# Retiming of weight splits, normalisation, rotary evacuation, cross-attention order and the final-norm tail in a fused retention/SGU/cross-attention/FFN step kernel

A Trainium2 kernel in Tile, reviewed for correctness before it was run.

## The reference

~~~python
import jax, jax.numpy as jnp
from jax import lax
import numpy as np
D_MODEL = 1024
BATCH = 1
SEQ = 1024
DEPTH = 1
DEC_BATCH = 8
DEC_SEQ = 4
PAST_LEN = 8192
PAGE_SIZE = 128
RET_HEADS = 4
RET_DK = D_MODEL // 8
RET_DV = 2 * RET_DK
RET_QK = RET_HEADS * RET_DK
RET_V = RET_HEADS * RET_DV
RET_CHUNK = 128
ROPE_BASE = 10000.0
SG_GROUPS = 4
SG_GW = D_MODEL // 8
SG_W = SG_GROUPS * SG_GW
SG_CHUNK = 128
X_HEADS = 4
X_DH = D_MODEL // 8
X_W = X_HEADS * X_DH
MEM_LEN = 256
N_BRANCH = 3
D_FF = 2816
CONV_W = 3
EPS = 1e-6
IN_WIDTHS = (RET_QK, RET_QK, RET_V, RET_V, SG_W, SG_W, X_W, N_BRANCH * D_MODEL)
IN_COLS = sum(IN_WIDTHS)
kernel_name = "retention_sgu_memxattn_convffn_step"
F32 = jnp.float32
def _rmsnorm(x, g):
    xf = x.astype(F32)
    y = xf * lax.rsqrt(jnp.mean(xf * xf, axis=-1, keepdims=True) + EPS)
    return (y * g.astype(F32)).astype(x.dtype)
def _stdnorm(xf):
    mu = jnp.mean(xf, axis=-1, keepdims=True)
    var = jnp.mean(jnp.square(xf - mu), axis=-1, keepdims=True)
    return (xf - mu) * lax.rsqrt(var + EPS)
def _rope(x, pos):
    d = x.shape[-1]
    inv = ROPE_BASE ** (-jnp.arange(0, d, 2, dtype=F32) / d)
    ang = pos.astype(F32)[:, None] * inv[None, :]
    cos = jnp.cos(ang)[None, :, None, :]
    sin = jnp.sin(ang)[None, :, None, :]
    x1, x2 = x[..., : d // 2], x[..., d // 2:]
    return jnp.concatenate([x1 * cos - x2 * sin, x1 * sin + x2 * cos], axis=-1)
def _retention_chunk(S, qkv, lg):
    q, k, v = qkv
    C = q.shape[1]
    n = jnp.arange(C, dtype=F32)
    diff = n[:, None] - n[None, :]
    causal = diff >= 0
    dmat = jnp.where(causal[None], jnp.exp(jnp.where(causal, diff, 0.0)[None] * lg[:, None, None]), 0.0)
    scores = jnp.einsum('bchd,bshd->bhcs', q, k) * dmat[None]
    inner = jnp.einsum('bhcs,bshe->bche', scores, v)
    q_decay = jnp.exp((n + 1.0)[:, None] * lg[None, :])
    cross = jnp.einsum('bchd,bhde->bche', q, S) * q_decay[None, :, :, None]
    k_decay = jnp.exp((C - 1.0 - n)[:, None] * lg[None, :])
    S_new = jnp.exp(C * lg)[None, :, None, None] * S + jnp.einsum('bchd,bche->bhde', k * k_decay[None, :, :, None], v)
    return S_new, inner + cross
def _retention_branch(q, k, v, g, pos, S0, gn_g, chunk):
    B, L = q.shape[:2]
    lg = jnp.log1p(-jnp.exp2(-5.0 - jnp.arange(RET_HEADS, dtype=F32)))
    qh = _rope(q.astype(F32).reshape(B, L, RET_HEADS, RET_DK), pos)
    kh = _rope(k.astype(F32).reshape(B, L, RET_HEADS, RET_DK), pos) * (RET_DK ** -0.5)
    vh = v.astype(F32).reshape(B, L, RET_HEADS, RET_DV)
    nc = L // chunk
    to_chunks = lambda t: jnp.swapaxes(t.reshape(B, nc, chunk, *t.shape[2:]), 0, 1)
    S_fin, o = lax.scan(lambda S, c: _retention_chunk(S, c, lg), S0.astype(F32),
                        (to_chunks(qh), to_chunks(kh), to_chunks(vh)))
    o = jnp.swapaxes(o, 0, 1).reshape(B, L, RET_HEADS, RET_DV)
    o = _stdnorm(o) * gn_g.astype(F32)
    out = jax.nn.silu(g.astype(F32)) * o.reshape(B, L, RET_V)
    return out.astype(q.dtype), S_fin
def _sgu_branch(u, v, ln_g, ws, bs):
    B, L, _ = u.shape
    C = min(SG_CHUNK, L)
    nc = L // C
    vn = _stdnorm(v.astype(F32)) * ln_g.astype(F32)
    vg = vn.reshape(B, nc, C, SG_GROUPS, SG_GW)
    w = jnp.tril(ws[:, :C, :C].astype(F32))
    bias = jnp.swapaxes(bs[:, :C].astype(F32), 0, 1)
    mixed = jnp.einsum('gts,bnsgc->bntgc', w, vg) + bias[None, None, :, :, None]
    out = u.astype(F32) * mixed.reshape(B, L, SG_W)
    return out.astype(u.dtype), vn.astype(u.dtype)
def _mem_kv(mem, g, w):
    B, M, _ = mem.shape
    kv = _rmsnorm(mem, g) @ w
    k, v = jnp.split(kv, 2, axis=-1)
    return k.reshape(B, M, X_HEADS, X_DH), v.reshape(B, M, X_HEADS, X_DH)
def _xattn(q, mk, mv):
    B, L, _ = q.shape
    qh = q.astype(F32).reshape(B, L, X_HEADS, X_DH)
    s = jnp.einsum('blhd,bmhd->bhlm', qh, mk.astype(F32)) * (X_DH ** -0.5)
    p = jax.nn.softmax(s, axis=-1)
    o = jnp.einsum('bhlm,bmhd->blhd', p, mv.astype(F32))
    return o.reshape(B, L, X_W).astype(q.dtype)
def _mixer_block(x, pos, S0, mk, mv, norm_g, w_in, b_gate, ret_gn_g, sg_ln_g, sg_ws, sg_bs,
                 w_br_ret, w_br_sg, w_br_x, w_o, ret_chunk):
    B, L, _ = x.shape
    h = _rmsnorm(x, norm_g)
    p = h @ w_in
    cuts = np.cumsum(IN_WIDTHS)[:-1].tolist()
    q, k, v, g, su, sv, xq, gt = jnp.split(p, cuts, axis=-1)
    o_ret, S_new = _retention_branch(q, k, v, g, pos, S0, ret_gn_g, ret_chunk)
    o_sg, v_rows = _sgu_branch(jax.nn.gelu(su), jax.nn.gelu(sv), sg_ln_g, sg_ws, sg_bs)
    o_x = _xattn(xq, mk, mv)
    g_ret, g_sg, g_x = jnp.split(jax.nn.sigmoid(gt + b_gate), N_BRANCH, axis=-1)
    merged = g_ret * (o_ret @ w_br_ret) + g_sg * (o_sg @ w_br_sg) + g_x * (o_x @ w_br_x)
    return x + merged @ w_o, S_new, v_rows
def _ffn_block(x, prev, norm_g, w_up, conv_w, conv_b, w_down):
    L = x.shape[1]
    z = _rmsnorm(x, norm_g) @ w_up
    zp = jnp.concatenate([prev.astype(z.dtype), z], axis=1)
    zc = conv_b + sum(conv_w[j] * zp[:, j:j + L] for j in range(CONV_W))
    a, b = jnp.split(zc, 2, axis=-1)
    return x + (jax.nn.gelu(a) * b) @ w_down, zp[:, L:]
def setup_inputs(seed: int = 0) -> dict:
    key = jax.random.key(seed)
    ks = jax.random.split(key, 32)
    nrm = lambda i, shape, s: jax.random.normal(ks[i], shape, F32) * s
    return {
        "x_prompt": nrm(0, (BATCH, SEQ, D_MODEL), 1.0),
        "x_sample": nrm(1, (DEC_BATCH, DEC_SEQ, D_MODEL), 1.0),
        "mem_prompt": nrm(2, (BATCH, MEM_LEN, D_MODEL), 1.0),
        "state_ret": nrm(3, (DEPTH, DEC_BATCH, RET_HEADS, RET_DK, RET_DV), 0.1),
        "state_conv": nrm(4, (DEPTH, DEC_BATCH, CONV_W - 1, 2 * D_FF), 1.0),
        "cache_mem_k": nrm(5, (DEPTH, DEC_BATCH, MEM_LEN, X_HEADS, X_DH), 1.0),
        "cache_mem_v": nrm(6, (DEPTH, DEC_BATCH, MEM_LEN, X_HEADS, X_DH), 1.0),
        "norm_mix_g": 1.0 + nrm(7, (DEPTH, D_MODEL), 0.02),
        "w_in": nrm(8, (DEPTH, D_MODEL, IN_COLS), D_MODEL ** -0.5),
        "b_gate": nrm(9, (DEPTH, N_BRANCH * D_MODEL), 0.01),
        "ret_gn_g": 1.0 + nrm(10, (DEPTH, RET_HEADS, RET_DV), 0.02),
        "sg_ln_g": 1.0 + nrm(11, (DEPTH, SG_W), 0.02),
        "sg_ws": nrm(12, (DEPTH, SG_GROUPS, SG_CHUNK, SG_CHUNK), SG_CHUNK ** -0.5),
        "sg_bs": 1.0 + nrm(13, (DEPTH, SG_GROUPS, SG_CHUNK), 0.01),
        "mem_norm_g": 1.0 + nrm(14, (DEPTH, D_MODEL), 0.02),
        "w_mem_kv": nrm(15, (DEPTH, D_MODEL, 2 * X_W), D_MODEL ** -0.5),
        "w_br_ret": nrm(16, (DEPTH, RET_V, D_MODEL), RET_V ** -0.5),
        "w_br_sg": nrm(17, (DEPTH, SG_W, D_MODEL), SG_W ** -0.5),
        "w_br_x": nrm(18, (DEPTH, X_W, D_MODEL), X_W ** -0.5),
        "w_o": nrm(19, (DEPTH, D_MODEL, D_MODEL), D_MODEL ** -0.5),
        "norm_ffn_g": 1.0 + nrm(20, (DEPTH, D_MODEL), 0.02),
        "w_up": nrm(21, (DEPTH, D_MODEL, 2 * D_FF), D_MODEL ** -0.5),
        "conv_w": nrm(22, (DEPTH, CONV_W, 2 * D_FF), CONV_W ** -0.5),
        "conv_b": nrm(23, (DEPTH, 2 * D_FF), 0.01),
        "w_down": nrm(24, (DEPTH, D_FF, D_MODEL), D_FF ** -0.5),
        "norm_final_g": 1.0 + nrm(25, (D_MODEL,), 0.02),
    }
def reference(x_prompt, x_sample, mem_prompt, state_ret, state_conv, cache_mem_k, cache_mem_v,
              norm_mix_g, w_in, b_gate, ret_gn_g, sg_ln_g, sg_ws, sg_bs, mem_norm_g, w_mem_kv,
              w_br_ret, w_br_sg, w_br_x, w_o, norm_ffn_g, w_up, conv_w, conv_b, w_down, norm_final_g):
    Bp, Lp, _ = x_prompt.shape
    Bs, Ls, _ = x_sample.shape
    pos_p = jnp.arange(Lp, dtype=jnp.int32)
    pos_s = PAST_LEN + jnp.arange(Ls, dtype=jnp.int32)
    xp, xs = x_prompt, x_sample
    ret_p, conv_p, mk_p_l, mv_p_l, ret_s, conv_s, sgv_s = [], [], [], [], [], [], []
    for l in range(DEPTH):
        mk_p, mv_p = _mem_kv(mem_prompt, mem_norm_g[l], w_mem_kv[l])
        S0 = jnp.zeros((Bp, RET_HEADS, RET_DK, RET_DV), F32)
        xp, Sp, _ = _mixer_block(xp, pos_p, S0, mk_p, mv_p, norm_mix_g[l], w_in[l], b_gate[l],
                                 ret_gn_g[l], sg_ln_g[l], sg_ws[l], sg_bs[l], w_br_ret[l],
                                 w_br_sg[l], w_br_x[l], w_o[l], min(RET_CHUNK, Lp))
        c0 = jnp.zeros((Bp, CONV_W - 1, 2 * D_FF), xp.dtype)
        xp, cp = _ffn_block(xp, c0, norm_ffn_g[l], w_up[l], conv_w[l], conv_b[l], w_down[l])
        xs, Ss, vs = _mixer_block(xs, pos_s, state_ret[l], cache_mem_k[l], cache_mem_v[l],
                                  norm_mix_g[l], w_in[l], b_gate[l], ret_gn_g[l], sg_ln_g[l],
                                  sg_ws[l], sg_bs[l], w_br_ret[l], w_br_sg[l], w_br_x[l], w_o[l], Ls)
        xs, cs = _ffn_block(xs, state_conv[l], norm_ffn_g[l], w_up[l], conv_w[l], conv_b[l], w_down[l])
        ret_p.append(Sp.astype(x_prompt.dtype))
        conv_p.append(cp)
        mk_p_l.append(mk_p)
        mv_p_l.append(mv_p)
        ret_s.append(Ss.astype(x_sample.dtype))
        conv_s.append(cs)
        sgv_s.append(vs)
    y_prompt = _rmsnorm(xp, norm_final_g)
    y_sample = _rmsnorm(xs, norm_final_g)
    return (y_prompt, y_sample, jnp.stack(ret_p), jnp.stack(conv_p), jnp.stack(mk_p_l),
            jnp.stack(mv_p_l), jnp.stack(ret_s), jnp.stack(conv_s), jnp.stack(sgv_s))
_first_inputs = setup_inputs
def setup_inputs(seed=0):
    import zlib
    import numpy as np
    out = dict(_first_inputs(seed))
    spreads = {}
    factors = {'b_gate': 8.0,
     'ret_gn_g': 8.0,
     'sg_ln_g': 2.778,
     'sg_bs': 8.0,
     'mem_norm_g': 2.884,
     'norm_ffn_g': 2.883,
     'conv_b': 7.955,
     'norm_final_g': 2.804}
    for name, (base, spread) in spreads.items():
        noise = np.random.default_rng([zlib.crc32(name.encode()), seed]).standard_normal(out[name].shape)
        drawn = base * np.exp(spread * noise) if base else spread * noise
        out[name] = __import__('jax').numpy.asarray(drawn.astype(out[name].dtype))
    for name, factor in factors.items():
        out[name] = (out[name] * factor).astype(out[name].dtype)
    return out
_narrow_inputs = setup_inputs
def setup_inputs(seed=0):
    out = dict(_narrow_inputs(seed))
    wider = {'cache_mem_k': 4.81,
     'cache_mem_v': 3.77,
     'ret_gn_g': 3.99,
     'sg_ln_g': 3.12,
     'sg_bs': 6.82,
     'mem_norm_g': 3.24,
     'norm_final_g': 3.15}
    for name, times in wider.items():
        mean = out[name].mean()
        out[name] = (mean + times * (out[name] - mean)).astype(out[name].dtype)
    return out
_drawn_inputs = setup_inputs
def setup_inputs(seed=0):
    import zlib
    import numpy as np
    out = dict(_drawn_inputs(seed))
    spreads = {}
    factors = {}
    for name, (base, spread) in spreads.items():
        noise = np.random.default_rng([zlib.crc32(name.encode()), seed]).standard_normal(out[name].shape)
        drawn = base * np.exp(spread * noise) if base else spread * noise
        out[name] = __import__('jax').numpy.asarray(drawn.astype(out[name].dtype))
    for name, factor in factors.items():
        out[name] = (out[name] * factor).astype(out[name].dtype)
    return out
~~~

## The kernel before

This version passed the check below.

Parts that the change does not touch are left out, as marked.

~~~python
from collections import deque
from contextlib import ExitStack
import concourse.bass as bass
import concourse.tile as tile
from concourse import mybir
from concourse._compat import with_exitstack
F32 = mybir.dt.float32
F32R = mybir.dt.float32r
AF = mybir.ActivationFunctionType
ALU = mybir.AluOpType
AX = mybir.AxisListType
P = 128
D = 1024
TP = 1024
NSAMP = 32
T = TP + NSAMP
CH = ((0, 384), (384, 384), (768, 288))
H = 4
DK = 128
DV = 256
MEM = 256
NUP = 44
NFF = 22
EPS = 1e-6
THREE = ((0, 0), (0, 1), (1, 0))
NSLOT = 40
VNM, VMN, VBG, VGN, VNF, VFN = 0, 8, 16, 40, 48, 56
NV = 64
VCW, VCB = 16 * NUP, 19 * NUP
NHC = VCB + NUP
CDM, CQM, CDS, CKD, CEQ, CKS, CES, CKM, CED = 0, 128, 384, 512, 516, 520, 524, 528, 536
NC_ = 540
def slab_order():
# ... lines 34 to 37 left out
    o += [("su", 2), ("vm", 0, 0), ("vm", 0, 1), ("su", 3), ("vm", 1, 0), ("vm", 1, 1)]
    o += [("sv", 0, 0), ("sv", 0, 1), ("xq", 0), ("sv", 1, 0), ("sv", 1, 1)]
    o += [("xq", m) for m in range(1, 4)]
    o += [("gb", m) for m in range(8)]
    o += [("gc", m) for m in range(8)]
    o += [("ga", m) for m in range(8)]
    o += [("bs", j) for j in range(4)]
    o += [("bx", j) for j in range(4)]
    o += [("br", m) for m in range(8)]
    o += [("wo", m, s) for s in range(2) for m in range(8)]
    for j in range(NFF):
        o += [("up", j), ("up", NFF + j)]
    o += [("dn", j) for j in range(NFF)]
    return o
SLABS = slab_order()
GATE0, GATE1 = SLABS.index(("gc", 2)), SLABS.index(("bs", 0))
FAST0, FAST1 = SLABS.index(("up", 1)), SLABS.index(("dn", 0))
PAIRS = {j: (("up", j), ("up", NFF + j)) for j in range(1, NFF)}
NG = 100
GKEYS = [("gc", m) for m in range(2, 8)] + [("ga", m) for m in range(8)]
PAIRS.update({NG + i: (GKEYS[2 * i], GKEYS[2 * i + 1]) for i in range(len(GKEYS) // 2)})
HW, QW = 528, 264
HA, HB = 248, 280
LO_DVE = [k for i, k in enumerate(SLABS) if k[0] in ("km", "vm") and i % 2] + [("sv", 0, 0), ("sv", 0, 1)]
@with_exitstack
def step_kernel(ctx: ExitStack, tc: tile.TileContext, xT, memT, wslab, cst, ident_d, rope, vec, sgc, sgm, sgs,
                sret, kc, vc, hist, yT, sretp, cstate, ckT, cv, srets, sgv):
    nc = tc.nc
    cp = ctx.enter_context(tc.tile_pool(name="cp", bufs=1))
    wp = ctx.enter_context(tc.tile_pool(name="wp", bufs=1))
    sp = ctx.enter_context(tc.tile_pool(name="sp", bufs=1))
    app = ctx.enter_context(tc.tile_pool(name="app", bufs=2, space=bass.MemoryType.PSUM))
    pctx = ctx.enter_context(ExitStack())
    mpp = pctx.enter_context(tc.tile_pool(name="mpp", bufs=2, space=bass.MemoryType.PSUM))
    dp = ctx.enter_context(tc.tile_pool(name="dp", bufs=1, space=bass.MemoryType.DRAM))
    def slot(name, dt=F32, shape=None):
        return sp.tile(shape or [P, T], dt, tag="S", name=name, bufs=NSLOT)
    def small(name, shape, bufs=2):
        return cp.tile(shape, F32, tag=name, name=name, bufs=bufs)
    def mp():
        return mpp.tile([P, 3, 512], F32, tag="mp", name="mp")
    def ap():
        return app.tile([P, 512], F32, tag="ap", name="ap")
# ... lines 81 to 86 left out
    def vtt(out, a, b, op):
        nc.vector.tensor_tensor(out=out, in0=a, in1=b, op=op)
    def ptt(out, a, b, op):
        nc.gpsimd.tensor_tensor(out=out, in0=a, in1=b, op=op)
    def stt(out, a, s, b, op0, op1):
        nc.vector.scalar_tensor_tensor(out=out, in0=a, scalar=s, in1=b, op0=op0, op1=op1)
    def f(t):
        return t.bitcast(F32) if t.dtype == F32R else t
    def psv(ps):
        return [ps[:, 0:2, 0:384], ps[:, 2, 0:288]]
    def seg(t):
        return [t[:, 0:768].rearrange("p (a b) -> p a b", a=2), t[:, 768:1056]]
    raws, hil, wst = {}, {}, {"d": 0, "p": 0, "live": 0, "end": GATE0, "max": 3}
    def w_dma():
        i = wst["d"]
        if i < wst["end"] and i - wst["p"] < 2:
            t = wp.tile([P, 1024], F32, tag="wr", name="wr", bufs=2)
# ... lines 104 to 106 left out
    def w_prep():
# ... lines 108 to 111 left out
        if wst["max"] == 3:
            hi = wp.tile([P, 1024], F32R, tag="wh", name="wh", bufs=3)
            lo = wp.tile([P, 1024], F32R, tag="wl", name="wl", bufs=3)
        else:
            hi, lo = slot("whs", F32R, [P, 1024]), slot("wls", F32R, [P, 1024])
        nc.scalar.copy(out=hi, in_=raw)
        (vtt if SLABS[i] in LO_DVE else ptt)(lo, raw, f(hi), ALU.subtract)
        hil[SLABS[i]] = (hi, lo)
        wst["p"] += 1
# ... lines 121 to 130 left out
    def w_ahead():
        if wst["live"] < wst["max"] and wst["p"] < wst["end"]:
            w_prep()
    gens, side = deque(), deque()
    rate = [0.0, 0.0]
    def step():
        while gens:
# ... lines 138 to 143 left out
    wait = []
    def later(n, fn):
        wait.append([n, fn])
    def hook(w=1.0):
        for e in wait:
            e[0] -= 1
        while wait and wait[0][0] <= 0:
            wait.pop(0)[1]()
        if side:
            (side.popleft() or int)()
        rate[1] += rate[0] * w
        while rate[1] >= 1.0:
            rate[1] -= 1.0
            step()
    def drain():
        while step():
            pass
    def fm2(ka, kb, ops, order):
        ps = (mp(), mp())
        ws = [[x.rearrange("p (k c) -> p k c", c=P) for x in w_get(key)] for key in (ka, kb)]
        for e in order:
# ... lines 165 to 172 left out
            for x, y in [(t, c) for c in chunks for t in terms] if k == 0 else [(t, c) for t in terms for c in chunks]:
                (i, (a, r)), (c, (c0, w)) = x, y
                mm(ps[u][:, c, 0:w], a[:, k, :], r[:, c0:c0 + w], start=(k == 0 and i == 0),
                   stop=(k == 7 and i == 2))
            if e in ((0, 5), (1, 5)):
                w_ahead()
            hook()
        w_free(kb)
        yield ps[1]
    def fm(key, ops, kbase=0, free=True):
        hi, lo = w_get(key)
        hv = hi.rearrange("p (k c) -> p k c", c=P)
        lv = lo.rearrange("p (k c) -> p k c", c=P)
        ps = mp()
        n = len(ops)
        for k in range(n):
            rh, rl = ops[k]
            for i, (a, r) in enumerate(((hv, rh), (hv, rl), (lv, rh))):
                for c, (c0, w) in enumerate(CH):
                    mm(ps[:, c, 0:w], a[:, kbase + k, :], r[:, c0:c0 + w],
                       start=(k == 0 and i == 0), stop=(k == n - 1 and i == 2))
            if k == 0 or k == 3:
                w_ahead()
            hook()
        if free:
            w_free(key)
        return ps
    def tm(keys, ops, evac, xsum):
        ws = [w_get(k) for k in keys]
        wv = [(a.rearrange("p (k c) -> p k c", c=256), b.rearrange("p (k c) -> p k c", c=256)) for a, b in ws]
        for g in range(3):
            ps = mp()
            for s in range(2):
                wh, wl = wv[s]
                for t in range(3 * g, 3 * g + 3):
                    o = ps[:, t % 3, 0:256]
                    for j in range(4):
# ... lines 210 to 217 left out
                        ah, al = ops[k]
                        sl = slice(t * P, t * P + P)
                        mm(o, ah[:, sl], wh[:, j, :], start=(k == 0), stop=False)
                        mm(o, ah[:, sl], wl[:, j, :], start=False, stop=False)
                        mm(o, al[:, sl], wh[:, j, :], start=False, stop=(k == 7))
                    if t < 8:
                        hook()
                if g == 0 and s == 1:
                    w_ahead()
            for j in range(3):
                u = 3 * g + j
                o = ps[:, j, 0:256]
                if u == 8:
                    nc.scalar.copy(out=xsum, in_=o[32:64])
                    vtt(xsum, o[0:32], xsum, ALU.add)
                    o = xsum
                evac(u, o)
        for k in keys:
            w_free(k)
    def split(src, name, sub=ptt):
        shape = list(src.shape)
        hi = slot(name + "h", F32R, shape)
        lo = slot(name + "l", F32R, shape)
        nc.scalar.copy(out=hi, in_=src)
        sub(lo, src, f(hi), ALU.subtract)
        return hi, lo
# ... lines 244 to 254 left out
    def rstd_cols(src, w, dst, s3, fine=False, slow=False):
        hi, lo = s3[:, 0:w], s3[:, w:2 * w]
        nc.scalar.copy(out=hi, in_=src)
        vtt(lo, src, f(hi), ALU.subtract)
        yield
# ... lines 260 to 289 left out
    with tc.manual_schedule():
        vecs = cp.tile([P, NV], F32, name="vecs")
        ident = cp.tile([P, P], F32, name="ident")
        ones = cp.tile([P, P], F32R, name="ones")
        epst = cp.tile([P, 1], F32, name="epst")
        nhalf = cp.tile([P, 9], F32, name="nhalf")
        rst = cp.tile([P, T], F32, name="rst")
        rtok = cp.tile([P, 9], F32, name="rtok")
        xs = cp.tile([P, 512], F32R, name="xs")
        xr = [slot("xr") for _ in range(8)]
        raw = [wp.tile([P, 1024], F32, tag="wr", name="wr", bufs=2) for _ in range(2)]
        first = [[wp.tile([P, 1024], F32R, tag=x, name=x, bufs=3) for x in ("wh", "wl")] for _ in range(2)]
# ... lines 302 to 312 left out
        cosT = slot("cosT")
        sinT = slot("sinT")
        cB = slot("cB")
        nc.vector.memset(f(ones), 1.0)
        nc.vector.memset(nhalf, -0.5)
        warm = cp.tile([P, 9], F32, name="warm")
        act(warm, nhalf)
        nc.vector.memset(epst, EPS)
        hops = [(slot("hh", F32R), slot("hl", F32R)) for _ in range(8)]
        def w_part(i, sl):
            hi, lo = first[i]
            nc.scalar.copy(out=hi[:, sl], in_=raw[i][:, sl])
            vtt(lo[:, sl], raw[i][:, sl], f(hi[:, sl]), ALU.subtract)
        def x_part(k, sl):
            hh, hl = hops[k]
            g = vecs[:, VNM + k:VNM + k + 1]
            act(hh[:, sl], xr[k][:, sl], scale=g)
            stt(hl[:, sl], xr[k][:, sl], g, f(hh[:, sl]), ALU.mult, ALU.subtract)
        w_part(0, slice(0, P))
        x_part(0, slice(0, C1))
# ... lines 333 to 340 left out
            act(xr[k], xr[k], AF.Square)
            for a, b in {1: ((1, 0),), 3: ((3, 2), (3, 1))}.get(k, ()):
                vtt(xr[a], xr[a], xr[b], ALU.add)
        for i in range(2):
            hil[SLABS[i]] = first[i]
        wst.update(d=2, p=2, live=2)
        w_dma()
        w_dma()
        dma(cosT, rope[0])
        dma(sinT, rope[1])
        dma(ident, ident_d)
        dma(cB[:, 0:NC_], cst)
        sst = xr[7]
        nc.vector.tensor_scalar(out=vecs[:, VBG:VBG + 32], in0=vecs[:, VBG:VBG + 32], scalar1=0.5, scalar2=None,
                                op0=ALU.mult)
        YA, YB = 14, 3
        def xnorm():
            for _ in range(YA):
                yield
            for k in range(4, 8):
                act(xr[k], xr[k], AF.Square)
                for a, b in {5: ((5, 4),), 7: ((7, 6), (7, 5), (7, 3))}.get(k, ()):
                    vtt(xr[a], xr[a], xr[b], ALU.add)
                yield
            for _ in range(YB):
                yield
            yield from rstd_all(sst)
            yield
            yield
            for j in range(3):
                a = ap()
# ... lines 372 to 384 left out
                for i in range(2):
                    nc.gpsimd.tensor_copy(xs[:, 64 * k + 32 * i:64 * k + 32 * i + 32], f(hops[k][i][:, TP:T]))
            vtt(early["q"], early["q"], rst, ALU.mult)
            yield
            vtt(early["k"], early["k"], rst, ALU.mult)
            yield
            vtt(cosT, cosT, rst, ALU.mult)
            yield
            vtt(sinT, sinT, rst, ALU.mult)
            yield
        early = {}
        gens.append(xnorm())
        def rope_evac(ps, name):
            sw = slot("sw")
            out = slot(name)
            for o, i, c in zip(seg(out), psv(ps), seg(cosT)):
                vtt(o, i, c, ALU.mult)
            for (a, b) in ((0, 64), (64, 0)):
                for o, i in zip(seg(sw), psv(ps)):
                    nc.scalar.copy(out=o[a:a + 64], in_=i[b:b + 64])
            ptt(sw, sw, sinT, ALU.mult)
            later(4, lambda: vtt(out, out, sw, ALU.add))
            return out
        def silu_evac(ps):
            th = slot("th")
            out = slot("silu")
            scaled(out, ps)
            act(th, out, AF.Tanh, scale=0.5)
            later(3, lambda: stt(out, th, 1.0, out, ALU.add, ALU.mult))
            return out
        gam = [1.0 - 2.0 ** (-5 - h) for h in range(H)]
        outq = []
        def retention(h, qt, kt, silu, V, st, s3, s0, s0s):
            V8 = lambda n, x=0: V[x][n // 4][:, (n % 4) * 256:(n % 4) * 256 + 256]
            ot = [slot("ort"), slot("ort")]
            onb = (cB[:, NC_:NC_ + 2 * DV], st[:, 0:2 * DV])
            rts = {}
            S = [None]
# ... lines 423 to 433 left out
            def norm_rows(src, dst, M, eps):
# ... lines 435 to 441 left out
                if copied:
                    nc.scalar.copy(out=dst, in_=src)
                ptt(rs[0:M], mv[0:M, 1:2], eps, ALU.add)
                ptt(rs[0:M], rs[0:M], nhalf[0:M, 0:1], ALU.pow)
                defer.append(lambda: nc.vector.tensor_scalar(out=dst, in0=dst, scalar1=mv[0:M, 0:1], scalar2=rs[0:M],
                                                             op0=ALU.subtract, op1=ALU.mult))
            def A(p):
# ... lines 449 to 451 left out
                for i in range(2):
                    sl = slice((2 * p + i) * P, (2 * p + i + 1) * P)
                    mm(a[:, i * P:(i + 1) * P], kt[:, sl], qt[:, sl])
                for i in range(2):
                    sl = slice((2 * p + i) * P, (2 * p + i + 1) * P)
                    nc.tensor.transpose(a[:, 256 + i * P:256 + (i + 1) * P], kt[:, sl], ident)
                r4 = rt[:, 0:1024].rearrange("p (i x c) -> p i x c", i=2, x=4)
                a4 = a.rearrange("p (x i c) -> p i x c", x=2, i=2)
# ... lines 460 to 572 left out
        scr = [dp.tile([P, T], F32, name=f"scr{i}") for i in range(16)]
        scx = [dp.tile([P, T], F32, name=f"scx{i}") for i in range(8)]
# ... lines 575 to 600 left out
        for h in range(H):
# ... lines 602 to 621 left out
            V = [[slot("V", F32R if fast else F32) for _ in range(2)] for _ in range(2 if fast else 1)]
# ... lines 623 to 673 left out
        mrs = cp.tile([P, 2], F32, name="mrs")
# ... lines 675 to 762 left out
        lmv = cp.tile([P, 9, 2], F32, name="lmv")
        lrs = cp.tile([P, 9], F32, name="lrs")
        def ln_row(t):
            M = P if t < 8 else 32
# ... lines 767 to 814 left out
        ksl, qsl = {}, {}
        def QS(h):
            if h < len(xq) and h not in qsl:
                qsl[h] = split(xq[h], "xq", vtt)
                xq[h] = None
        def KS(h, i):
            if h < H:
                ksl.setdefault(h, {})[i] = split(kcl[h][i], "kc")
        def xattn(h):
            KT, VM = ktv
# ... lines 825 to 866 left out
            def XB(p):
# ... lines 868 to 875 left out
                vtt(t[:, 512:1024], a, f(t)[:, 0:512], ALU.subtract)
            def XC(p):
                a = ap()
                for half in range(2):
                    for j, (x, y) in enumerate(THREE):
                        c0 = 512 * y + half * 256
                        mm(a[:, 0:256], VM[x][:, half * 512 + h * P:half * 512 + (h + 1) * P], pt[p][:, c0:c0 + 256],
                           start=(half == 0 and j == 0), stop=(half == 1 and j == 2))
                nc.vector.tensor_copy(ox[:, p * 256:(p + 1) * 256], a[:, 0:256])
                pt.pop(p)
            def VS(i):
                vs[i] = split(vcs[i].rearrange("p b a d -> p (b a) d"), "vc")
            ya = [None]
            def YA(i):
                if i == 0:
                    ya[0] = ap()
# ... lines 892 to 899 left out
                if i == 1:
                    kc_load(h + 1)
                    sm = ys[0:32, 0:256]
                    nc.scalar.copy(out=sm, in_=o[32:64])
                    vtt(sm, o[0:32], sm, ALU.add)
                    soft(sm.unsqueeze(1), ys[0:32, 256:512].unsqueeze(1), 32, 1)
            def YB():
                a = ap()
                for half in range(2):
                    nc.tensor.transpose(a[:, half * 32:half * 32 + 32], ys[0:32, 256 + half * P:256 + (half + 1) * P],
                                        ident[0:32, 0:32])
                pt = a[:, 0:64].rearrange("p (h t) -> p h t", h=2)
                nc.scalar.copy(out=phl[:, :, 0, :], in_=pt)
                vtt(phl[:, :, 1, :], pt, f(phl[:, :, 0, :]), ALU.subtract)
                for half in range(2):
                    for j in range(2):
                        (ptt if j else vtt)(pm3[:, half, :, j, :],
                                            f(phl[:, half, j, :]).unsqueeze(1).to_broadcast([P, 8, 32]), qmask, ALU.mult)
            yc = [None]
            def YC(i):
# ... lines 920 to 929 left out
                        mm(o[0:64], pm3[:, half, b].rearrange("p a t -> p (a t)"), vh[:, j, :], start=(n == 0),
                           stop=(n == 15))
                        if n == 0:
                            mm(o[0:32], pm3[:, 0, 0, 0, :], vl[:, 0, :], start=False, stop=False)
                if i == 1:
                    vc_load(h + 1)
                    d = ys[0:32, 256:384]
                    nc.scalar.copy(out=d, in_=o[32:64])
                    vtt(d, o[0:32], d, ALU.add)
            def YD():
                a = ap()
                nc.tensor.transpose(a[:, 0:32], ys[0:32, 256:384], ident[0:32, 0:32])
                nc.vector.tensor_copy(ox[:, TP:T], a[:, 0:32])
            for fn, *a in ((XA, 0), (YA, 0), (XA, 1), (YA, 1), (XB, 0), (VS, 0), (XB, 1), (XC, 0), (VS, 1), (XA, 2), (YB,),
                           (XC, 1), (XB, 2), (XA, 3), (YC, 0), (XC, 2), (KS, h + 1, 0), (XB, 3), (YC, 1),
                           (KS, h + 1, 1), (XC, 3), (QS, h + 1), (YD,)):
                while defer:
                    defer.pop(0)()
                fn(*a)
                if fn not in (VS, KS, QS):
                    yield
            later(4, lambda: dma(scr[12 + h], ox))
        def reload(idx, dst):
            raw = {}
            for j in range(2):
                raw[j] = slot("opr")
                dma(raw[j], scr[idx[j]])
            for j in range(len(idx)):
                yield
                dst.append(split(raw.pop(j), "op"))
                if j + 2 < len(idx):
                    raw[j + 2] = slot("opr")
                    dma(raw[j + 2], scr[idx[j + 2]])
# ... lines 963 to 970 left out
        def xq_unit(m):
            ps = fm(("xq", m), hops)
            t = slot("xq")
            for o, i, r in zip(seg(t), psv(ps), seg(rst)):
                stt(o, i, scale, r, ALU.mult, ALU.mult)
            xq.append(t)
        rate[0] = 1.0
        sv_unit(0)
        xq_unit(0)
# ... lines 980 to 982 left out
        sv_unit(1)
        later(4, lambda: dma(sgv, sgS[0:32, 512:1024]))
        rate[0] = 1.05
        gens.append(sgu())
        def first_keys():
            for i in range(2):
                KS(0, i)
                yield
                yield
# ... lines 992 to 996 left out
        X = {}
        def x_split(name, k, src, sub):
            while len(X.setdefault(name, [])) <= k // 2:
                X[name].append((slot("xh", F32R), slot("xl", F32R)))
            hi, lo = xop(name, k)
            nc.scalar.copy(out=hi, in_=src)
            if sub:
                sub(lo, src, f(hi), ALU.subtract)
# ... lines 1005 to 1010 left out
        def f_dma(j):
            if j in PAIRS:
                fraw[j] = [wp.tile([P, 1024], F32, tag="wr", name="wr", bufs=2) for _ in range(2)]
                for t, key in zip(fraw[j], PAIRS[j]):
                    dma(t, wslab[SLABS.index(key)])
        def f_parts(j, names, src, own=False, sub=ptt):
            if own:
                hi, lo = slot("fh", F32R, [P, 1024]), slot("fl", F32R, [P, 1024])
            else:
                hi = wp.tile([P, 1024], F32R, tag="wh", name="wh", bufs=3)
                lo = wp.tile([P, 1024], F32R, tag="wl", name="wl", bufs=3)
# ... lines 1022 to 1027 left out
        fsum = {}
        def f_sums(j, sub, sub34=ptt):
            a11, a12, a21, a22 = f_quads(j)
            fsum[j] = (slot("fs"), slot("fs"))
# ... lines 1032 to 1034 left out
            return lambda: (sub34(s3, a11, a21, ALU.subtract), sub34(s4, a12, s2, ALU.subtract))
        def f_prep0(j, own=False, sub=ptt):
            fw[j] = {}
            f_parts(j, ("a11", "a12"), fraw[j][0], own, sub)
        def f_prep1(j, own=False, sub=ptt):
            f_parts(j, ("s2", "s3"), fsum[j][0][:, 0:1024], own, sub)
        def f_prep2(j, own=False, sub=ptt):
            f_parts(j, ("s1", "s4"), fsum[j][1][:, 0:1024], own, sub)
        def f_prep3(j, sub=ptt):
            a22 = f_quads(j)[3]
            t = slot("f22", F32R)
# ... lines 1046 to 1051 left out
        def prod(w, name, ps=None, start=True, stop=True, tick=None, cutlast=True):
            if ps is None:
                ps = bpp.tile([P, 2, 512], F32, tag="bp", name="bp", bufs=3)
            ch = ((0, 0, HA), (1, HA, HB)) if cutlast and name in ("B12", "B22", "T1") else ((0, 0, QW), (1, QW, QW))
            wh, wl = [x.rearrange("p (k c) -> p k c", c=P) for x in w]
            for k in range(4):
                xh, xl = xop(name, k)
                for i, (a, r) in enumerate(((wh, xh), (wh, xl), (wl, xh))):
                    for q, c0, n in ch:
                        mm(ps[:, q, 0:n], a[:, k, :], r[:, c0:c0 + n], start=(start and k == 0 and i == 0),
                           stop=(stop and k == 3 and i == 2))
                if tick:
                    tick()
            return ps
        def put(ps, out, tmp=None):
            if tmp is None:
                nc.scalar.copy(out=quarters(out), in_=ps[:, :, 0:QW])
            else:
                vtt(quarters(out), ps[:, :, 0:QW], quarters(tmp), ALU.add)
# ... lines 1071 to 1074 left out
        sg = [[dp.tile([P, T], F32, name=f"sg{b}{m}") for m in range(8)] for b in range(3)]
        BR = {"ga": 0, "gb": 1, "gc": 2}
        def gate_out(t, key):
            br, m = BR[key[0]], key[1]
            act(t, t, AF.Tanh, scale=0.5, bias=vecs[:, VBG + 8 * br + m:VBG + 8 * br + m + 1])
            later(3, lambda: dma(sg[br][m], t))
        def gate(key):
            ps = fm(key, hops)
            t = slot("th")
# ... lines 1084 to 1086 left out
        def g_load():
            hg.append(slot("hx"))
            dma(hg[-1], xT[len(hg) - 1])
        def g_scale(k):
            stt(hg[k], hg[k], vecs[:, VNM + k:VNM + k + 1], rst, ALU.mult, ALU.mult)
# ... lines 1092 to 1102 left out
            vtt(gh(k, 1), gh(k + 4, 1), gh(k, 1), ALU.subtract)
        def g4(k):
            vtt(gh(k + 4, 0), gh(k + 4, 0), g2v(k), ALU.subtract)
        B22s = lambda k: x_split("B22", k, gh(k + 4, 1), vtt)
        G2s = lambda k: x_split("T2", k, g2v(k), vtt)
        G1s = lambda k: x_split("T1", k, gh(k, 0), vtt)
        G3s = lambda k: x_split("T3", k, gh(k, 1), vtt)
        G4s = lambda k: x_split("T4", k, gh(k + 4, 0), vtt)
        both = lambda fn, k: lambda: (fn(k), fn(k + 1))
        gsum = []
        for m in range(8):
            if m == 6:
                side.extend([g_load] * 8)
            if m == 7:
                side.extend([lambda k=k: g_scale(k) for k in range(8)])
            gate(("gb", m))()
        drain()
        rate[0] = 0.0
        side.extend([lambda: f_dma(NG), lambda: G0s(0), both(G0s, 1), lambda: f_prep0(NG), both(G0s, 3), both(G0s, 5),
                     lambda: G0s(7), lambda: gsum.append(f_sums(NG, vtt, vtt))])
        gate(("gc", 0))()
        side.extend([lambda: gsum[0](), lambda: f_prep2(NG, sub=vtt), both(g1, 0), both(g1, 2),
                     lambda: f_prep3(NG, sub=vtt), both(g2, 0), both(g2, 2)])
        out1 = [gate(("gc", 1))]
        pctx.close()
        bpp = pctx.enter_context(tc.tile_pool(name="bpp", bufs=3, space=bass.MemoryType.PSUM))
        todo = deque([
            both(B22s, 0), both(B22s, 2), both(G2s, 0), both(G2s, 2), out1[0], lambda: f_prep1(NG, sub=vtt),
            both(g3, 0), both(g3, 2), both(G3s, 0), both(G3s, 2), None, both(G1s, 0), both(G1s, 2), both(g4, 0),
            both(g4, 2), None, both(G4s, 0), both(G4s, 2)])
        def do():
            for e in wait:
                e[0] -= 1
            while wait and wait[0][0] <= 0:
                wait.pop(0)[1]()
            if todo:
                (todo.popleft() or int)()
        acc, thc, tha = [], [], []
        bg = reload([8 + g for g in range(4)], bops)
        cg = reload([12 + g for g in range(4)], cops)
        def g_get(lst, br, n):
            while len(lst) < min(n, 8):
                lst.append(slot("th"))
                dma(lst[-1], sg[br][len(lst) - 1])
        for j in range(NG, NG + len(GKEYS) // 2):
            ka, kb = PAIRS[j]
            first, last = j == NG, j + 1 not in PAIRS
# ... lines 1150 to 1212 left out
        mpp = pctx.enter_context(tc.tile_pool(name="mpp3", bufs=2, space=bass.MemoryType.PSUM))
# ... lines 1214 to 1344 left out
        bpp = pctx.enter_context(tc.tile_pool(name="bpp2", bufs=3, space=bass.MemoryType.PSUM))
# ... lines 1346 to 1367 left out
        sca = [dp.tile([P, T], F32, name=f"sca{i}") for i in range(NFF)]
# ... lines 1369 to 1391 left out
        def ticks():
            for e in wait:
                e[0] -= 1
            while wait and wait[0][0] <= 0:
                wait.pop(0)[1]()
        h = hs
        B1 = lambda k: ("B12", "B22")[k // 4]
        A = lambda k: (h_scale(k, 1), x_split(B1(k), k % 4, h(k, 1), None))
        L = lambda k, sub: x_low(B1(k), k % 4, h(k, 1), sub)
# ... lines 1401 to 1576 left out
            pa.tap(1)
            yield
            pa.tap(0)
            pa.gelu()
            yield
            pb.tap(1)
            yield
            pb.tap(0)
            yield
            conv_end(NFF - 1, pa, pb)
            yield
        next(first_dn)
        pctx.close()
        mpp = pctx.enter_context(tc.tile_pool(name="mpp2", bufs=2, space=bass.MemoryType.PSUM))
        gens.append(last_conv())
        rate[0] = 1.0
        def dn_get(g):
            ws = []
            for j in (2 * g, 2 * g + 1):
                hi, lo = w_get(("dn", j))
                ws.append((hi.rearrange("p (k c) -> p k c", c=P), lo.rearrange("p (k c) -> p k c", c=P)))
            return ws
        def terms(g, ws):
            r = []
            for x in range(2):
                ah, al = acts[2 * g + x]
                r += [(ws[x][0], ah), (ws[x][1], ah), (ws[x][0], al)]
            return r
        def dn_free(g):
            for j in (2 * g, 2 * g + 1):
                w_free(("dn", j))
                del acts[j]
        def down(g):
            ws = dn_get(g)
            tr = terms(g, ws)
            for m in range(8):
                ps = mp()
                for i, (a, r) in enumerate(tr):
                    for c, (c0, w) in enumerate(CH):
                        mm(ps[:, c, 0:w], a[:, m, :], r[:, c0:c0 + w], start=(i == 0), stop=(i == 5))
                for o, i in zip(seg(x2t[m]), psv(ps)):
                    vtt(o, o, i, ALU.add)
                if m in (1, 3, 5):
                    w_ahead()
                if m in (2, 4):
                    a_split(2 * g + m // 2 + 1)
                    a_load(2 * g + m // 2 + 3)
                hook()
            dn_free(g)
        G = NFF // 2
        FG = 2
        for g in range(G - FG):
            down(g)
        for j in range(NFF - 2 * FG + 2, NFF):
            a_split(j)
        ssf = slot("ssf")
        rsy = slot("rsy")
        sy3 = slot("sy3", F32R)
        FCH = ((0, 512), (512, 288), (800, 256))
        def fin(c):
            c0, w = FCH[c]
            r = rsy[:, c0:c0 + w]
            yield
            yield from rstd_cols(ssf[:, c0:c0 + w], w, r, sy3, fine=True)
            for m in range(0, 8, 2):
                y = slot("y", shape=[P, 2, 512])
                for i in range(2):
                    ptt(y[:, i, 0:w], x2t[m + i][:, c0:c0 + w], r, ALU.mult)
                later(2, lambda m=m, y=y: dma(yT[m:m + 2, :, c0:c0 + w].rearrange("m p t -> p m t"), y[:, :, 0:w]))
                yield
        def fin_last(sqs):
            c0, w = FCH[2]
            r = rsy[:, c0:c0 + w]
            a = ap()[:, 0:w]
            mm(a, ones, sy3[:, 0:w], stop=False)
            mm(a, ones, sy3[:, w:2 * w], start=False, stop=False)
            for i in range(2):
                mm(a, f(ones), sqs[i], start=False, stop=(i == 1))
            t = slot("rn")
            rstd_sum(a, r, t[:, 0:w])
            x = lambda m: x2t[m][:, c0:c0 + w]
            g = lambda m: vecs[:, VFN + m:VFN + m + 1]
            for m in (3, 7):
                act(x(m), x(m), scale=g(m))
            newton(r, t[:, 0:w], t[:, w:2 * w])
            for m in range(0, 8, 2):
                y = slot("y", shape=[P, 2, 512])
                for i in range(2):
                    if m + i in (3, 7):
                        ptt(y[:, i, 0:w], x(m + i), r, ALU.mult)
                    else:
                        stt(y[:, i, 0:w], x(m + i), g(m + i), r, ALU.mult, ALU.mult)
                dma(yT[m:m + 2, :, c0:c0 + w].rearrange("m p t -> p m t"), y[:, :, 0:w])
        trs = []
        last_sq = []
        def fin_evac(c, us, pss):
            c0, w = FCH[c]
            sl = slice(c0, c0 + w)
            sqs = {}
            for m in us:
                vtt(x2t[m][:, sl], x2t[m][:, sl], pss[m], ALU.add)
            for m in us:
                sqs[m] = ssf[:, sl] if m == 0 else slot("sq")[:, 0:w]
                act(sqs[m], x2t[m][:, sl], AF.Square)
            for m in us:
                if c == 2 and m > 5:
                    last_sq.append(sqs[m])
                elif m:
                    vtt(ssf[:, sl], ssf[:, sl], sqs[m], ALU.add)
            if c == 2 and us[-1] == 5:
                nc.scalar.copy(out=sy3[:, 0:w], in_=ssf[:, sl])
                vtt(sy3[:, w:2 * w], ssf[:, sl], f(sy3[:, 0:w]), ALU.subtract)
            for m in us:
                if c < 2:
                    act(x2t[m][:, sl], x2t[m][:, sl], scale=vecs[:, VFN + m:VFN + m + 1])
        rate[0] = 1.0
        for c, (c0, w) in enumerate(FCH):
            for ms in ((range(0, 6), (6, 7)) if c == 0 else (range(0, 3), range(3, 6), (6, 7))):
                pss = {}
                for m in ms:
                    if m % 3 == 0:
                        ps = mp()
                    pss[m] = ps[:, m % 3, 0:w]
                if c == 2 and 7 in pss:
                    pss[7] = ap()[:, 0:w]
                for x in range(FG):
                    if c == 0 and m == 5:
                        while wst["p"] < len(SLABS):
                            w_prep()
                        if x == FG - 1:
# ... lines 1707 to 1709 left out
                        trs.append(terms(G - FG + x, dn_get(G - FG + x)))
                    early_m = tuple(ms)[0:3] if c == 0 and x == FG - 1 and len(ms) == 6 else ()
                    for m in early_m:
                        for i, (a, r) in enumerate(trs[x][0:5]):
                            mm(pss[m], a[:, m, :], r[:, c0:c0 + w], start=False, stop=False)
                    for m in ms:
                        for i, (a, r) in enumerate(trs[x]):
                            if m not in early_m or i == 5:
                                mm(pss[m], a[:, m, :], r[:, c0:c0 + w], start=(x == 0 and i == 0),
                                   stop=(x == FG - 1 and i == 5))
                        if x == FG - 1:
                            if m % 3 == 2 or m == 7 or (m == 6 and c == 2):
                                fin_evac(c, [u for u in ms if m - m % 3 <= u <= m and (c < 2 or m < 7 or u == 7)], pss)
                            if c:
                                hook()
# ... lines 1725 to 1761 left out
def _layout(np, i):
# ... lines 1763 to 1765 left out
    A = {}
# ... lines 1767 to 1771 left out
    S = np.empty((len(SLABS), P, 1024), np.float32)
# ... lines 1773 to 1808 left out
    A["sgc"] = np.concatenate([one(bs), one(np.tile(bs[:, None, 0:4], (1, 8, 1))),
                               ws.transpose(2, 0, 1).reshape(P, 512), one(g("sg_ln_g"))], 1)
    A["sgs"] = np.tile(ws[:, 0:4, 0:4].transpose(2, 0, 1)[None, :, :, None, :], (8, 1, 1, 8, 1)).reshape(32, P)
# ... lines 1812 to 1818 left out
_INS = ["xT", "memT", "wslab", "cst", "ident", "rope", "vec", "sgc", "sgm", "sgs", "sret", "kc", "vc", "hist"]
_OUTS = [("yT", (8, P, T)), ("sretp", (H, DK, DV)), ("cstate", (P, NUP, 18)), ("ckT", (P, H, MEM)),
         ("cv", (P, 2, 512)), ("srets", (H, DK, 8, DV)), ("sgv", (32, 512))]
def build(shapes):
    import concourse.bacc as _bacc
    nc = _bacc.Bacc("TRN2", target_bir_lowering=False, num_devices=1)
    args = [nc.dram_tensor(f"in_{n}", shapes[n], F32, kind="ExternalInput").ap() for n in _INS]
    args += [nc.dram_tensor(f"out_{n}", s, F32, kind="ExternalOutput").ap() for n, s in _OUTS]
# ... lines 1827 to 1829 left out
def kernel(**inputs):
    import numpy as np
    from concourse.bass_utils import run_bass_kernel_spmd as _run
    A = _layout(np, inputs)
# ... lines 1834 to 1839 left out
    C = np.ascontiguousarray
# ... lines 1841 to 1849 left out
~~~

## The change

The edit rebalances engine queues without changing the arithmetic. Some weight low-part subtractions move from GpSimd to the Vector engine, weight preparation shifts one k-step later, and several evacuations are deferred or reordered so that PSUM and the Scalar engine are freed sooner. The final RMS norm now closes its partial sum of squares after output block 2 instead of block 5. It keeps that split in its own tile `sy4` and feeds the remaining five squares straight into the ones-matmul. The second column chunk's normalisation also starts later, and part of the first chunk's scaling goes to the Vector engine.

~~~diff
--- before.py
+++ after.py
@@ -58,8 +58,10 @@
 PAIRS.update({NG + i: (GKEYS[2 * i], GKEYS[2 * i + 1]) for i in range(len(GKEYS) // 2)})
 HW, QW = 528, 264
 HA, HB = 248, 280
 LO_DVE = [k for i, k in enumerate(SLABS) if k[0] in ("km", "vm") and i % 2] + [("sv", 0, 0), ("sv", 0, 1)]
+LO_DVE += [("wo", m, 1) for m in range(8)]
+LO_DVE += [("xq", 2), ("xq", 3)]
 @with_exitstack
 def step_kernel(ctx: ExitStack, tc: tile.TileContext, xT, memT, wslab, cst, ident_d, rope, vec, sgc, sgm, sgs,
                 sret, kc, vc, hist, yT, sretp, cstate, ckT, cv, srets, sgv):
     nc = tc.nc
@@ -190,9 +192,9 @@
             for i, (a, r) in enumerate(((hv, rh), (hv, rl), (lv, rh))):
                 for c, (c0, w) in enumerate(CH):
                     mm(ps[:, c, 0:w], a[:, kbase + k, :], r[:, c0:c0 + w],
                        start=(k == 0 and i == 0), stop=(k == n - 1 and i == 2))
-            if k == 0 or k == 3:
+            if k == 1 or k == 4:
                 w_ahead()
             hook()
         if free:
             w_free(key)
@@ -352,9 +354,9 @@
         dma(cB[:, 0:NC_], cst)
         sst = xr[7]
         nc.vector.tensor_scalar(out=vecs[:, VBG:VBG + 32], in0=vecs[:, VBG:VBG + 32], scalar1=0.5, scalar2=None,
                                 op0=ALU.mult)
-        YA, YB = 14, 3
+        YA, YB = 11, 3
         def xnorm():
             for _ in range(YA):
                 yield
             for k in range(4, 8):
@@ -396,15 +398,23 @@
         gens.append(xnorm())
         def rope_evac(ps, name):
             sw = slot("sw")
             out = slot(name)
+            def turn():
+                for (a, b) in ((0, 64), (64, 0)):
+                    for o, i in zip(seg(sw), psv(ps)):
+                        nc.scalar.copy(out=o[a:a + 64], in_=i[b:b + 64])
+            if h == 0:
+                turn()
             for o, i, c in zip(seg(out), psv(ps), seg(cosT)):
                 vtt(o, i, c, ALU.mult)
-            for (a, b) in ((0, 64), (64, 0)):
-                for o, i in zip(seg(sw), psv(ps)):
-                    nc.scalar.copy(out=o[a:a + 64], in_=i[b:b + 64])
-            ptt(sw, sw, sinT, ALU.mult)
-            later(4, lambda: vtt(out, out, sw, ALU.add))
+            if h:
+                turn()
+            if h:
+                later(2, lambda: ptt(sw, sw, sinT, ALU.mult))
+            else:
+                ptt(sw, sw, sinT, ALU.mult)
+            later(5 if h else 4, lambda: vtt(out, out, sw, ALU.add))
             return out
         def silu_evac(ps):
             th = slot("th")
             out = slot("silu")
@@ -941,9 +951,9 @@
                 nc.tensor.transpose(a[:, 0:32], ys[0:32, 256:384], ident[0:32, 0:32])
                 nc.vector.tensor_copy(ox[:, TP:T], a[:, 0:32])
             for fn, *a in ((XA, 0), (YA, 0), (XA, 1), (YA, 1), (XB, 0), (VS, 0), (XB, 1), (XC, 0), (VS, 1), (XA, 2), (YB,),
                            (XC, 1), (XB, 2), (XA, 3), (YC, 0), (XC, 2), (KS, h + 1, 0), (XB, 3), (YC, 1),
-                           (KS, h + 1, 1), (XC, 3), (QS, h + 1), (YD,)):
+                           (QS, h + 1), (KS, h + 1, 1), (XC, 3), (YD,)):
                 while defer:
                     defer.pop(0)()
                 fn(*a)
                 if fn not in (VS, KS, QS):
@@ -1114,9 +1124,9 @@
             if m == 6:
                 side.extend([g_load] * 8)
             if m == 7:
                 side.extend([lambda k=k: g_scale(k) for k in range(8)])
-            gate(("gb", m))()
+            later(2, gate(("gb", m)))
         drain()
         rate[0] = 0.0
         side.extend([lambda: f_dma(NG), lambda: G0s(0), both(G0s, 1), lambda: f_prep0(NG), both(G0s, 3), both(G0s, 5),
                      lambda: G0s(7), lambda: gsum.append(f_sums(NG, vtt, vtt))])
@@ -1588,9 +1598,9 @@
         next(first_dn)
         pctx.close()
         mpp = pctx.enter_context(tc.tile_pool(name="mpp2", bufs=2, space=bass.MemoryType.PSUM))
         gens.append(last_conv())
-        rate[0] = 1.0
+        rate[0] = 0.5
         def dn_get(g):
             ws = []
             for j in (2 * g, 2 * g + 1):
                 hi, lo = w_get(("dn", j))
@@ -1630,29 +1640,30 @@
         for j in range(NFF - 2 * FG + 2, NFF):
             a_split(j)
         ssf = slot("ssf")
         rsy = slot("rsy")
-        sy3 = slot("sy3", F32R)
+        sy3, sy4 = slot("sy3", F32R), slot("sy4", F32R)
         FCH = ((0, 512), (512, 288), (800, 256))
         def fin(c):
             c0, w = FCH[c]
             r = rsy[:, c0:c0 + w]
-            yield
+            for _ in range(3 if c else 1):
+                yield
             yield from rstd_cols(ssf[:, c0:c0 + w], w, r, sy3, fine=True)
             for m in range(0, 8, 2):
                 y = slot("y", shape=[P, 2, 512])
                 for i in range(2):
-                    ptt(y[:, i, 0:w], x2t[m + i][:, c0:c0 + w], r, ALU.mult)
+                    (vtt if c == 0 and m < 4 else ptt)(y[:, i, 0:w], x2t[m + i][:, c0:c0 + w], r, ALU.mult)
                 later(2, lambda m=m, y=y: dma(yT[m:m + 2, :, c0:c0 + w].rearrange("m p t -> p m t"), y[:, :, 0:w]))
                 yield
         def fin_last(sqs):
             c0, w = FCH[2]
             r = rsy[:, c0:c0 + w]
             a = ap()[:, 0:w]
-            mm(a, ones, sy3[:, 0:w], stop=False)
-            mm(a, ones, sy3[:, w:2 * w], start=False, stop=False)
-            for i in range(2):
-                mm(a, f(ones), sqs[i], start=False, stop=(i == 1))
+            mm(a, ones, sy4[:, 0:w], stop=False)
+            mm(a, ones, sy4[:, w:2 * w], start=False, stop=False)
+            for i in range(len(sqs)):
+                mm(a, f(ones), sqs[i], start=False, stop=(i == len(sqs) - 1))
             t = slot("rn")
             rstd_sum(a, r, t[:, 0:w])
             x = lambda m: x2t[m][:, c0:c0 + w]
             g = lambda m: vecs[:, VFN + m:VFN + m + 1]
@@ -1678,15 +1689,15 @@
             for m in us:
                 sqs[m] = ssf[:, sl] if m == 0 else slot("sq")[:, 0:w]
                 act(sqs[m], x2t[m][:, sl], AF.Square)
             for m in us:
-                if c == 2 and m > 5:
+                if c == 2 and m > 2:
                     last_sq.append(sqs[m])
                 elif m:
                     vtt(ssf[:, sl], ssf[:, sl], sqs[m], ALU.add)
-            if c == 2 and us[-1] == 5:
-                nc.scalar.copy(out=sy3[:, 0:w], in_=ssf[:, sl])
-                vtt(sy3[:, w:2 * w], ssf[:, sl], f(sy3[:, 0:w]), ALU.subtract)
+            if c == 2 and us[-1] == 2:
+                nc.scalar.copy(out=sy4[:, 0:w], in_=ssf[:, sl])
+                vtt(sy4[:, w:2 * w], ssf[:, sl], f(sy4[:, 0:w]), ALU.subtract)
             for m in us:
                 if c < 2:
                     act(x2t[m][:, sl], x2t[m][:, sl], scale=vecs[:, VFN + m:VFN + m + 1])
         rate[0] = 1.0
~~~

## The check

The check is the build for the chip, then a run in the instruction-level simulator with its race detector on. The run must end, and the outputs must be finite and agree with the reference within bounds. The ways it can end:

A. it passes
B. a data race: two accesses to the same memory (SBUF, PSUM or DRAM) that nothing orders, a PSUM bank conflict among them
C. a semaphore race: a wait that different increments can meet, or an increment or clear that is not ordered with a wait and can change what the wait sees
D. deadlock or hang: instructions wait on each other for ever, whether the build finds the cycle, the simulator stops, or the run times out
E. NaN or inf turns up in an output or on the way
F. wrong values: finite, but they differ from the reference by more than the check allows
G. a read of memory that was never written or still holds another tile's data, or an access out of bounds
H. the build refuses the kernel: no space, an operand or instruction that the hardware rules do not allow, or a check of the builder such as low-precision accumulation
I. the chip stops the program with an error

## The review, before the run

**Final norm, `last_sq` and `sy4`.** For c == 2 the blocks arrive as us = [0,1,2], [3,4,5], [6], [7].
- Block 0 squares into `ssf`, and blocks 1 and 2 are added to it.
- At `us[-1] == 2` the sum is split into `sy4`.
- `m > 2` then appends 3, 4, 5, 6 and 7, five entries. Each square is counted once.
- `fin_last` loops over `len(sqs)` and sets `stop` on the last, so the accumulation group closes.
- Had `sy3` been kept, the earlier split would have been overwritten by `fin(1)`, which uses `sy3` in `rstd_cols`. The separate `sy4` removes that.
- Width fits: 2·256 columns in a 1056-wide slot. `sy3` still needs at most 2·512.
- The three squares kept longer plus `sy4` raise slot use by about four.
- A rough count at the end is x2t 8, four norm tiles, up to 16 for weights and activations, five squares, up to four `y` and one or two temporaries. That is 38 to 40 of `NSLOT = 40`: tight, but it appears to fit.

**Rotary evacuation.** `turn` reads `ps` inside the call, so no PSUM read is deferred.
- For h > 0 the queue receives `later(2, ptt…)` and then `later(5, vtt…)`. `wait` is popped from the front, so the multiply precedes the add.
- `5 if h else 4` is evaluated at the call, so a later change of `h` does no harm.
- `h` is a free variable and must be bound. The only head loop shown is `for h in range(H)`, and its hidden lines are the likely callers.
- One consumer is `retention`. V allocation follows in the same loop, and its projection gives many hooks before the generator can read `qt` or `kt`. For that consumer, moving from 4 to 5 is covered.

**`YA` from 14 to 11.** `early["q"]` and `early["k"]` must exist, with their adds emitted, before being multiplied by `rst`.
- `fm2` gives 16 hooks, and the k add comes four later, at about hook 20.
- `xnorm` now spends 11 + 4 + 3 = 18 steps before `rstd_all`. Its own yields, two more and the transpose loop follow.
- At one step per hook the multiply falls near step 25 or later. The `cosT` and `sinT` scaling comes after that. The order holds with less margin.

**`w_ahead` at k 1 and 4.** Four-k calls now prepare once instead of twice, but two such calls appear to share a slab (`kbase`), so supply still matches use. In the gate phase one preparation per `fm` is enough. `gc 1` is prepared during `gb 7`, before `f_dma(NG)` claims the `wr` buffers.

**`later(2, gate(("gb", m)))`.** `gate` still runs its matmuls at once; only the returned tanh-and-store is delayed. The last one fires inside `gc 0`, well before the `sg` reload. `th` lives two hooks longer, but the peak with the eight `hx` loads comes later in the same `fm`.

**`QS` before `KS(h+1, 1)` and `XC(3)`.** Two slots are taken before `pt[3]` is released, so use is one higher for a moment. My estimate there is about 37. If `xq[h+1]` were not ready the call would do nothing; the `h not in qsl` guard points to a second call site.

**`rate[0] = 0.5`.** By `down(8)`, where `a_load(21)` is issued, 64 hooks have given 32 steps. `last_conv` shows five yields plus a hidden part, so `sca[21]` should be written first. Its tiles stay live over more weight preparations, which is the other slot risk.

**Engines and operands.** The `LO_DVE` additions and the `vtt` in `fin(0)` are elementwise on SBUF with equal start partitions. Tile orders them through tracked accesses. The arithmetic is the same apart from summation order.

The place that deserves the least trust is the 40-slot "S" tag during `last_conv` and the final norm. A Scalar-engine instruction waiting there for a slot that is freed by Scalar work queued behind it would be a build-time deadlock.

A 73%, B 4%, C 1%, D 9%, E 1%, F 5%, G 3%, H 3%, I 1%.

Forecast: A.

## The result

The version passed the check. It also gave the right result on a Trainium2 chip.

## Which parts matter

Each of these was run through the same check:

- the change without its part at lines 62 to 194 (from `@with_exitstack`) of the kernel before: passed the check
- the change without its part at lines 356 to 406 (from `YA, YB = 14, 3`) of the kernel before: passed the check
- the change without its part at lines 1651 to 1688 (from `mm(a, ones, sy3[:, 0:w], stop=False)`) of the kernel before: passed the check

## Why

The full version passed and gave the right result on the chip, so the task is to say what keeps each risky edit correct.

**Final sum of squares.** For c == 2 the calls have us = [0, 1, 2], [3, 4, 5], [6] and [7].
- Blocks 0 to 2 gather in `ssf`, and only then does `if c == 2 and us[-1] == 2:` split it into `sy4`.
- Under `if c == 2 and m > 2:` the other five squares go to `last_sq`, and `for i in range(len(sqs)):` adds them all. Each block counts once.
- Keeping `range(2)` would have dropped blocks 5, 6 and 7. Moving the split but keeping `m > 5` would have added blocks 3 to 5 to `ssf` after it was read. Either gives wrong values in columns 800 to 1055 (not run).

**`sy4` beside `sy3`.** `fin(1)` still writes `sy3` through `rstd_cols`, now after three yields. The new split is emitted when c == 2 has made only two hooks. With one shared tile, `fin(1)` could write its halves before `fin_last` reads them. Whether it would depends on where `fin(1)` is queued, which is in lines left out (not run). The run without the 1651–1688 part went back to `sy3` with the split after block 5 and kept the three yields. It passed, but it does not test a shared tile with the early split.

**Rotary evacuation.** For h > 0 the multiply is queued by `later(2, …)` before the add is queued by `later(5 …)`.
- `hook` pops only `wait[0]`, so the add cannot overtake the multiply whatever the counts. Queuing them the other way round would add an unmultiplied `sw` (not run).
- `turn()` runs before `return out`, so no read of `ps` is deferred.
- For h == 0 the read of `sinT` stays immediate. `xnorm` later multiplies `early["q"]`, `early["k"]`, `cosT` and `sinT` by `rst`, so the head-0 rotation has to read the tables unscaled and finish its add before that.
- Lowering `YA` to 11 brings the scaling three steps nearer. The run without this part, which put back the old `rope_evac` as well, passed too, so each spacing fits with its own rotary order.

**Delayed gates.** `later(2, gate(("gb", m)))` holds no PSUM buffer for longer if the returned function does not read PSUM. The unchanged code points to this: `out1 = [gate(("gc", 1))]` is followed by `pctx.close()`, and `out1[0]` runs later from `todo`. The last `gb` callable is due on the second hook of `gc 0`, and its store three hooks after it runs; an older entry still in front of `wait` could delay either. The reads in `g_get` come after that.

**`rate[0] = 0.5`.** Each `down` makes eight hooks. `a_load(2 * g + m // 2 + 3)` asks for 21 at g = 8, m = 4, which is after 68 hooks, or 34 steps. `last_conv` must have stored `sca[21]` by then if the load reads it. Part of that generator is left out, so its length rests on the pass. A much lower rate would put the load before the store (not run).

**`w_ahead` and `LO_DVE`.** An eight-operand `fm` still gets two chances, at k = 1 and k = 4. `LO_DVE` changes only which engine does the same subtraction. The change also passed without this part.

**`QS` one step earlier.** The guard `h < len(xq)` makes a too-early call do nothing, and a later lookup in `qsl` (in lines left out) would then find no entry from it. The pass shows that this did not happen, or that another call filled the entry.

**Not settled.** The margin in the 40 `S` slots is not shown; only that no deadlock arose. No run left out the `QS`, gate, rate or `fin` edits alone.

## On a chip

The chip run also gave the right result, so for that run the pass leaves no question of correctness open; speed is not shown. By the Trainium skill's page on SBUF, a Vector instruction with two SBUF inputs contends with GpSimd instructions that read SBUF, and the later one fully blocks, so the subtractions moved to Vector can cost or save time without changing a value.

## The review in hindsight

The forecast was right. Two steps decided it: the count of squares, "`m > 2` then appends 3, 4, 5, 6 and 7, five entries", and the remark that `wait` "is popped from the front, so the multiply precedes the add". Both rest on printed lines and close two places where a small slip would give wrong numbers.

Some steps were thinner. That "only the returned tanh-and-store is delayed" was stated without a line. Support for it was printed: `out1[0]` already runs after `pctx.close()`. That `sy3` "would have been overwritten by `fin(1)`" was put as certain, although the place where `fin(1)` is queued is not printed. The slot count, "38 to 40 of `NSLOT = 40`", was an estimate, and the review fairly kept its largest doubt there. The 32 steps at rate 0.5 are the count at the start of `down(8)`; at the load itself it is 34, which leaves slightly more room.

## What to carry to other kernels

When a running sum is closed earlier, list the terms added before the close and those passed on after it, and check that each appears once and that the final loop runs over the real count. When work is deferred through a queue, check that the queue keeps producer before consumer, and that the deferred function no longer reads a buffer about to be reused. When a helper's rate drops, count its steps up to the first load of what it stores.
